# A change to a kernel

A Trainium2 kernel in Tile. Each change is traced through the code before it is run; then its result is given, and at the end why.

## The inputs

From the reference program:

~~~python
D_MODEL = 1024
BATCH = 1
SEQ = 256
DEPTH = 2
EPS = 1e-6
CHUNK = 64
CONV_K = 4
GDN_HEADS = 4
GDN_HEAD_DIM = 128
GDN_DIM = GDN_HEADS * GDN_HEAD_DIM
SSM_HEADS = 8
SSM_HEAD_DIM = 64
SSM_INNER = SSM_HEADS * SSM_HEAD_DIM
SSM_GROUPS = 2
SSM_STATE = 128
SSM_CONV_DIM = SSM_INNER + 2 * SSM_GROUPS * SSM_STATE
MLA_HEADS = 4
MLA_Q_LORA = 512
MLA_KV_LORA = 256
MLA_NOPE = 128
MLA_ROPE = 64
MLA_V = 128
MLA_DIM = MLA_HEADS * MLA_V
ROPE_THETA = 10000.0
Q_BLOCK = 128
N_BRANCH = 3
FFN_DIM = 2816
N_EXPERTS = 8
TOP_K = 2
EXPERT_DIM = 3584
MOE_BLOCK = 256
N_DENSE = (DEPTH + 1) // 2
N_MOE = DEPTH // 2
IN_SPLITS = (
    3 * GDN_DIM,
    GDN_DIM,
    GDN_HEADS,
    GDN_HEADS,
    SSM_INNER,
    SSM_CONV_DIM,
    SSM_HEADS,
    MLA_Q_LORA,
    MLA_KV_LORA,
    MLA_ROPE,
    N_BRANCH * D_MODEL,
)
IN_DIM = sum(IN_SPLITS)
kernel_name = 'hybrid_gdn_ssd_mla_moe_block'
~~~

The reference program's inputs, by name, type and shape:

~~~text
x: float32 [1, 256, 1024]
c: float32 [1, 1024]
positions: int32 [1, 256]
w_ada: float32 [2, 1024, 6144]
b_ada: float32 [2, 6144]
w_in: float32 [2, 1024, 7504]
gdn_conv_w: float32 [2, 4, 1536]
gdn_a_log: float32 [2, 4]
gdn_dt_bias: float32 [2, 4]
gdn_norm_w: float32 [2, 128]
ssm_conv_w: float32 [2, 4, 1024]
ssm_conv_b: float32 [2, 1024]
ssm_a_log: float32 [2, 8]
ssm_dt_bias: float32 [2, 8]
ssm_d: float32 [2, 8]
ssm_norm_w: float32 [2, 512]
mla_q_norm_w: float32 [2, 512]
mla_w_uq: float32 [2, 512, 768]
mla_kv_norm_w: float32 [2, 256]
mla_w_uk: float32 [2, 256, 512]
mla_w_uv: float32 [2, 256, 512]
w_branch_a: float32 [2, 512, 1024]
w_branch_b: float32 [2, 512, 1024]
w_branch_c: float32 [2, 512, 1024]
w_out: float32 [2, 1024, 1024]
ffn_w_gate: float32 [1, 1024, 2816]
ffn_w_up: float32 [1, 1024, 2816]
ffn_w_down: float32 [1, 2816, 1024]
moe_router: float32 [1, 1024, 8]
moe_w_gate: float32 [1, 8, 1024, 3584]
moe_w_up: float32 [1, 8, 1024, 3584]
moe_w_down: float32 [1, 8, 3584, 1024]
final_norm_w: float32 [1024]
~~~

## The kernel

This version passes the check below. Parts that the changes do not touch are left out, as marked.

~~~python
import math
from contextlib import ExitStack
import numpy as np
import concourse.bass as bass
import concourse.tile as tile
from concourse import mybir
from concourse._compat import with_exitstack
F32 = mybir.dt.float32
F32R = mybir.dt.float32r
I32 = mybir.dt.int32
U32 = mybir.dt.uint32
AF = mybir.ActivationFunctionType
OP = mybir.AluOpType
AX = mybir.AxisListType
PSUM = bass.MemoryType.PSUM
P = 128
D = 1024
S = 256
NT = S // P
KD = D // P
DEPTH = 2
FFN = 2816
NE = 8
ED = 3584
EPS = 1e-6
BIG = 1e30
C_ID, C_U, C_MASK, C_MQ, C_FREQ, C_IOTA, C_SU, C_LVL, C_LT0 = 0, 128, 256, 384, 512, 544, 673, 801, 1697
NCST = 1825
PP_GCONV, PP_SCONV, PP_SBIAS, PP_GNW, PP_SNW, PP_QNW, PP_KNW, PP_ALOG, PP_DTB, PP_SD, PP_BADA = (
    0, 48, 80, 88, 89, 93, 97, 99, 111, 123, 127)
NPP = 127 + 48
# ... lines 32 to 50 left out
def trunk_kernel(ctx, tc, a, out, dbg=None):
    nc = tc.nc
    V, A, G, T = nc.vector, nc.scalar, nc.gpsimd, nc.tensor
    dbg = dbg or {}
    cp = ctx.enter_context(tc.tile_pool(name="cp", bufs=1))
    wp = ctx.enter_context(tc.tile_pool(name="wp", bufs=2))
    pp = ctx.enter_context(tc.tile_pool(name="pp", bufs=2, space=PSUM))
    cst = cp.tile([P, NCST], F32, name="cst")
    cT = cp.tile([P, KD], F32, name="cT")
    nc.scalar.dma_start(cT, a["c"])
    nc.scalar.dma_start(cst[:, :C_U], a["consts"][:, :C_U])
    xs = cp.tile([P, NT, D], F32, name="xs")
# ... lines 63 to 65 left out
    for l in range(DEPTH):
        t = cp.tile([P, NPP], F32, name=f"pv{l}")
        nc.scalar.dma_start(t, a["params"][l])
        pv.append(t)
    rt = cp.tile([P, KD, NE], F32, name="rt")
    nc.scalar.dma_start(rt, a["moe_router"][0].rearrange("(k p) n -> p k n", p=P))
    pos = cp.tile([P, NT], I32, name="pos")
# ... lines 73 to 75 left out
    U = cst[:, C_U:C_U + P]
    mask = cst[:, C_MASK:C_MASK + P]
    maskq = cst[:, C_MQ:C_MQ + P]
    ones = cp.tile([P, P], F32, name="ones")
    G.memset(ones, 1.0)
    sc_c = cp.tile([P, KD], F32, name="sc_c")
    A.activation(sc_c, cT, AF.Silu)
    hpool = tc.tile_pool(name="hp", bufs=1)
    hp_ = hpool.__enter__()
    hh = hp_.tile([P, KD, S], F32R, name="hh")
    hl = hp_.tile([P, KD, S], F32R, name="hl")
    def bc(ap, n):
        return ap.unsqueeze(2).to_broadcast([ap.shape[0], ap.shape[1], n])
    def tap(name, ap):
        if name in dbg:
            nc.gpsimd.dma_start(dbg[name], ap)
    def mm(o, l, r, start, stop):
        T.matmul(o, l, r, start=start, stop=stop, skip_group_check=True)
    def mm3(o, lh, ll, rh, rl, start, stop):
        mm(o, lh, rh, start, False)
        mm(o, lh, rl, False, False)
        mm(o, ll, rh, False, stop)
    nsm = [0]
    def small(w, name, dt=F32, bufs=2):
        return cp.tile([P, w], dt, name=name, tag=name, bufs=bufs)
    def rsqrt(y, v, scale, post=1.0):
        n = v.shape[-1]
        d = small(n, f"rsq_d{n}")
        V.tensor_scalar(d, v, scale, EPS, op0=OP.mult, op1=OP.add)
        si = small(n, f"rsq_i{n}", I32)
        V.tensor_scalar(si, d.bitcast(I32), 1, None, op0=OP.arith_shift_right)
# ... lines 107 to 121 left out
    extra = {}
    turn = [0]
    def raw_tile():
        own, more = 3, extra.get("bufs", 0)
        i = turn[0] % (own + more)
        turn[0] += 1
        if i < own:
            return wp.tile([P, 2048], F32, name="raw", tag="raw", bufs=own)
        return extra["pool"].tile([P, 2048], F32, name="raw", tag="rawx", bufs=more)
    ahead = []
    def load_raw(src, k, n, raw=None):
        raw = raw_tile() if raw is None else raw
        nc.sync.dma_start(raw[:, :k * n].rearrange("p (k n) -> p k n", k=k),
                          src.rearrange("(k p) n -> p k n", p=P))
        return raw
    def chunk(src, k, n):
# ... lines 138 to 140 left out
        for k0 in range(0, k, step):
            m = min(step, k - k0) * n
            hi = wp.tile([P, 1024], F32R, name="whi", tag="whi", bufs=3)
            lo = wp.tile([P, 1024], F32R, name="wlo", tag="wlo", bufs=3)
# ... lines 145 to 151 left out
    def mmtile():
        return pp.tile([P, 512], F32, name="mmt", tag="mm", bufs=4)
    def trtile():
        return pp.tile([P, 512], F32, name="trt", tag="sm", bufs=3)
    def smtile():
        return pp.tile([P, 512], F32, name="smt", tag="sm", bufs=3)
    def sstile():
        return pp.tile([P, 512], F32, name="sst", tag="ss", bufs=1)
    modc = [cp.tile([P, 48], F32, name=f"modc{l}") for l in range(DEPTH)]
    def ada_chunk(l, j):
        acc = wp.tile([P, 512], F32, name="acc", tag="acc", bufs=2)
        for half in range(2):
            raw = load_raw(a["w_ada"][l, half * 512:(half + 1) * 512, j * 512:(j + 1) * 512], 4, 512)
            for k in range(4):
                w = raw[:, k * 512:(k + 1) * 512]
                s = sc_c[:, half * 4 + k:half * 4 + k + 1]
                if half == 0 and k == 0:
                    V.tensor_scalar(acc, w, s, None, op0=OP.mult)
                else:
                    V.scalar_tensor_tensor(acc, w, s, acc, op0=OP.mult, op1=OP.add)
        bcol = pv[l][:, PP_BADA + 4 * j:PP_BADA + 4 * j + 4]
        kind = j // 2
        ps = mmtile()
        for b in range(4):
            mm(ps[:, b:b + 1], acc[:, b * P:(b + 1) * P], ones[:, 0:1], True, True)
        m = modc[l][:, 4 * j:4 * j + 4]
        V.scalar_tensor_tensor(m, ps[:, :4], 1.0 if kind in (1, 4) else 0.0, bcol, op0=OP.add, op1=OP.add)
        if kind == 2:
            V.tensor_scalar(m, m, 0.5, None, op0=OP.mult)
    def mod_row(dst, l, kind, c):
        ps = smtile()
        for b in range(4):
            j = kind * 8 + c * 4 + b
            mm(ps[:, b * P:(b + 1) * P], modc[l][:, j:j + 1].to_broadcast([P, P]), ident, True, True)
        A.activation(dst, ps, AF.Copy)
    def transposes(src, nblk, evac, pst=trtile):
        for b0 in range(0, nblk, 2):
            ps = pst()
            nb = min(2, nblk - b0)
            for j in range(nb):
                for t in range(NT):
                    T.transpose(ps[:, j * S + t * P:j * S + (t + 1) * P], src(t, b0 + j), ident)
            for j in range(nb):
                evac(b0 + j, ps[:, j * S:(j + 1) * S])
    def rms_scale(junk):
        ss = small(2 * NT, "ss")
        for c in range(2):
            for t in range(NT):
                A.activation(junk(t, c), xs[:, t, c * 512:(c + 1) * 512], AF.Square,
                             accum_out=ss[:, c * NT + t:c * NT + t + 1])
        V.tensor_add(ss[:, :NT], ss[:, :NT], ss[:, NT:])
        rs = small(NT, "rs")
        rsqrt(rs, ss[:, :NT], 1.0 / D)
        return rs
    def rms_rows(xn):
        rs = rms_scale(lambda t, c: xn[t][c])
        for t in range(NT):
            for c in range(2):
                V.tensor_scalar(xn[t][c], xs[:, t, c * 512:(c + 1) * 512], rs[:, t:t + 1], None, op0=OP.mult)
# ... lines 211 to 215 left out
        def finish(b, tmp):
            A.activation(hh[:, b], tmp, AF.Copy)
            V.tensor_sub(hl[:, b], tmp, hh[:, b].bitcast(F32))
        if between is None:
            def evac(b, ps):
                tmp = wt()
                A.activation(tmp, ps, AF.Identity, scale=col(isc, b), bias=col(ish, b))
                finish(b, tmp)
# ... lines 224 to 232 left out
    cosT = cp.tile([P, NT, 32], F32, name="cosT")
    sinT = cp.tile([P, NT, 32], F32, name="sinT")
    def rope_tables(pool):
        pf = small(NT, "posf")
        V.tensor_copy(pf, pos)
        tmp = lambda name: pool.tile([P, NT, 32], F32, name=name, tag="w2k", bufs=16)
# ... lines 239 to 260 left out
    def softplus(dst, x, n, pool):
        t = lambda nm: pool.tile([P, n], F32, name="sp_" + nm, tag="sp_" + nm, bufs=1)
        ax = t("a")
        V.scalar_tensor_tensor(ax, x, -1.0, x, op0=OP.mult, op1=OP.max)
        V.tensor_scalar(ax, ax, 80.0, None, op0=OP.min)
        e = t("e")
        A.activation(e, ax, AF.Exp, scale=-1.0)
        d = t("d")
        V.tensor_scalar(d, e, 2.0, None, op0=OP.add)
# ... lines 270 to 278 left out
        V.scalar_tensor_tensor(p, p, 1.0, s, op0=OP.add, op1=OP.mult)
        V.tensor_scalar(dst, x, 0.0, None, op0=OP.max)
        V.scalar_tensor_tensor(dst, p, 2.0, dst, op0=OP.mult, op1=OP.add)
    def mixer(l, ada, before=None):
        with tc.tile_pool(name=f"mx{l}", bufs=1, reuse_waits="tile") as mp, \
                tc.tile_pool(name=f"mb{l}", bufs=1, reuse_waits="tile", side="right") as bp, \
                tc.tile_pool(name=f"mc{l}", bufs=1, reuse_waits="tile", side="right") as qp:
            w2n = 16
            def wg(name, dt=F32):
                return mp.tile([P, 512], dt, name=name, tag="w2k", bufs=w2n)
            def wm(name, dt=F32):
                return qp.tile([P, 512], dt, name=name, tag="wm", bufs=9)
            def wz(name, dt=F32):
                return qp.tile([P, 512], dt, name=name, tag="wz", bufs=4)
            def c1(name, dt=F32):
                return bp.tile([P, S], dt, name=name, tag="c1k", bufs=20)
            def cl(name, dt=F32):
                return bp.tile([P, S], dt, name=name, tag="cl", bufs=12)
# ... lines 297 to 299 left out
            def next_ada():
                if ada:
                    ada_chunk(*ada.pop(0))
# ... lines 303 to 331 left out
            def tok_chunk(col0, n, src=None):
                pss = [mmtile(), mmtile()]
                for half in range(2):
                    w = (win if src is None else src)[half * 512:(half + 1) * 512, col0:col0 + n]
                    hi, lo = chunk(w, 4, n)
                    for t in range(NT):
                        for k in range(4):
                            kk = half * 4 + k
                            mm3(pss[t][:, :n], hh[:, kk, t * P:(t + 1) * P], hl[:, kk, t * P:(t + 1) * P], hi[k],
                                lo[k], kk == 0, kk == KD - 1)
                return pss
            h4 = lambda x: x.rearrange("p (h n) -> p h n", h=4)
            yh, yl = {}, {}
            def put_y(br, b, ps, nw):
                yh[br, b] = (cl if br == 2 else c1)("yh", F32R)
                yl[br, b] = (cl if br == 2 else c1)("yl", F32R)
                A.activation(yh[br, b], ps, AF.Copy, scale=nw)
                V.scalar_tensor_tensor(yl[br, b], ps, nw, yh[br, b].bitcast(F32), op0=OP.mult, op1=OP.subtract)
            sz = {}
            def z_chunk(nm, c0):
                pss = tok_chunk(c0, 512)
                for t in range(NT):
                    sz[nm, t] = wz("sz")
                    A.activation(sz[nm, t], pss[t], AF.Silu)
# ... lines 356 to 360 left out
            krr = mp.tile([P, NT, 64], F32, name="krr")
            spx = mp.tile([P, NT, 16], F32, name="spx")
# ... lines 363 to 381 left out
            def put_lat(nm, b, ps, nw):
                th, tl = cl("lh", F32R), cl("ll", F32R)
                lat[nm, b] = (th, tl)
                A.activation(th, ps, AF.Copy, scale=nw)
                V.scalar_tensor_tensor(tl, ps, nw, th.bitcast(F32), op0=OP.mult, op1=OP.subtract)
# ... lines 387 to 428 left out
            def put_rope(b, ps):
                r = cl("ropeT")
                A.activation(r, ps, AF.Copy)
                ropeT.append(r)
# ... lines 433 to 459 left out
            PT = {}
# ... lines 461 to 504 left out
            sp = mp.tile([P, NT * 16], F32, name="sp")
            softplus(sp, spx.rearrange("p t n -> p (t n)"), NT * 16, mp)
            sp3 = sp.rearrange("p (t n) -> p t n", t=NT)
            nega = mp.tile([P, 12], F32, name="nega")
            A.activation(nega, par[:, PP_ALOG:PP_ALOG + 12], AF.Exp)
            gad = mp.tile([P, NT, 12], F32, name="gad")
            for t in range(NT):
                V.scalar_tensor_tensor(gad[:, t], sp3[:, t, :12], -1.0, nega, op0=OP.mult, op1=OP.mult)
            beta = mp.tile([P, NT, 4], F32, name="beta")
# ... lines 514 to 518 left out
            gc = mp.tile([P, 4, 12], F32, name="gc")
            V.tensor_copy(gc, psc[:, :48])
            eg = mp.tile([P, 4], F32, name="eg")
            A.activation(eg, gc[:, 1, :4], AF.Exp)
            neg_eg = mp.tile([P, 4], F32, name="neg_eg")
            V.tensor_scalar(neg_eg, eg, -1.0, None, op0=OP.mult)
            kdd = mp.tile([P, 12], F32, name="kdd")
            V.tensor_sub(kdd, gc[:, 2], gc[:, 0])
            kde = mp.tile([P, 4], F32, name="kde")
            A.activation(kde, kdd[:, :4], AF.Exp)
            def decay(t, c0, n, dst, pst=smtile):
                ps = pst()
                for h in range(n):
                    mm(ps[:, h * P:(h + 1) * P], gad[:, t, c0 + h:c0 + h + 1].to_broadcast([P, P]), U, True, True)
                for h in range(n):
                    V.scalar_tensor_tensor(dst[:, h * P:(h + 1) * P], ps[:, h * P:(h + 1) * P],
                                           gc[:, t, c0 + h:c0 + h + 1], mask, op0=OP.subtract, op1=OP.min)
                A.activation(dst, dst, AF.Exp)
                return ps
# ... lines 538 to 564 left out
            def ssm_x(t):
                ps = sstile()
                for b in range(4):
                    T.transpose(ps[:, b * P:(b + 1) * P], xbc[b][:, t * P:(t + 1) * P], ident)
                Xd.append(wm("X"))
                V.tensor_mul(h8(Xd[t]), h8(ps), bc(sp3[:, t, 4:12], 64))
            def ssm_cb(g):
                ps = sstile()
                for i, (s_, l_) in enumerate(((0, 0), (0, 1), (1, 1))):
                    mm(ps[:, i * P:(i + 1) * P], xbc[4 + g][:, s_ * P:(s_ + 1) * P], xbc[6 + g][:, l_ * P:(l_ + 1) * P],
                       True, True)
                cbs.append(wm("cb"))
                A.activation(cbs[g][:, :384], ps[:, :384], AF.Copy)
            def ssm_m(g, t):
                E = wm("Es")
# ... lines 580 to 622 left out
            def ssm_step():
                if stages:
                    f, *ar = stages.pop(0)
                    f(*ar)
# ... lines 627 to 645 left out
            E = []
# ... lines 647 to 759 left out
            tg = bp.tile([P, NT, 3 * D], F32, name="tg")
# ... lines 761 to 784 left out
            def evac(b, ps):
                A.activation(hh[:, b], ps, AF.Copy)
                V.tensor_sub(hl[:, b], ps, hh[:, b].bitcast(F32))
            transposes(lambda t, b: mg[t][b // 4][:, (b % 4) * P:(b % 4 + 1) * P], KD, evac)
            for c in range(2):
# ... lines 790 to 793 left out
                for t in range(NT):
                    tmp = wg("ot")
                    V.tensor_mul(tmp, pss[t], g1)
                    G.tensor_add(xs[:, t, cs], xs[:, t, cs], tmp)
            tap(f"x1_{l}", xs)
    def dense_ffn(l, ada):
        with tc.tile_pool(name=f"ff{l}", bufs=1, reuse_waits="tile") as fp:
            make_hT(lambda name: fp.tile([P, 512], F32, name=name, tag="w2k", bufs=4),
                    lambda: fp.tile([P, S], F32, name="htmp", tag="cl", bufs=2), l, 3, 4)
            KF = FFN // P
            ah = fp.tile([P, KF, S], F32R, name="ah")
            al = fp.tile([P, KF, S], F32R, name="al")
            for c0 in range(0, FFN, 512):
                n = min(512, FFN - c0)
                res = []
                for nm in ("ffn_w_gate", "ffn_w_up"):
                    pss = [mmtile(), mmtile()]
                    for half in range(2):
                        hi, lo = chunk(a[nm][0, half * 512:(half + 1) * 512, c0:c0 + n], 4, n)
                        for t in range(NT):
                            for k in range(4):
                                kk = half * 4 + k
                                mm3(pss[t][:, :n], hh[:, kk, t * P:(t + 1) * P], hl[:, kk, t * P:(t + 1) * P], hi[k],
                                    lo[k], kk == 0, kk == KD - 1)
                    res.append(pss)
                acts = []
                for t in range(NT):
                    sg = fp.tile([P, 512], F32, name="sg", tag="sg", bufs=4)
                    A.activation(sg[:, :n], res[0][t][:, :n], AF.Silu)
                    V.tensor_mul(sg[:, :n], sg[:, :n], res[1][t][:, :n])
                    acts.append(sg)
                def evac(b, ps):
                    kk = c0 // P + b
                    A.activation(ah[:, kk], ps, AF.Copy)
                    V.tensor_sub(al[:, kk], ps, ah[:, kk].bitcast(F32))
                transposes(lambda t, b: acts[t][:, b * P:(b + 1) * P], n // P, evac)
# ... lines 830 to 832 left out
            for k0 in range(0, KF, 2):
                hi, lo = chunk(a["ffn_w_down"][0, k0 * P:(k0 + 2) * P, :], 2, D)
                for t in range(NT):
                    for k in range(2):
                        kk = k0 + k
                        for c in range(2):
                            cs = slice(c * 512, (c + 1) * 512)
                            mm3(pss[t][c], ah[:, kk, t * P:(t + 1) * P], al[:, kk, t * P:(t + 1) * P], hi[k][:, cs],
                                lo[k][:, cs], kk == 0, kk == KF - 1)
                if ada and k0 % 4 == 2:
                    ada_chunk(*ada.pop(0))
            while ada:
                ada_chunk(*ada.pop(0))
            for c in range(2):
                cs = slice(c * 512, (c + 1) * 512)
                g2 = fp.tile([P, 512], F32, name="g2", tag="g2", bufs=2)
                mod_row(g2, l, 5, c)
                for t in range(NT):
                    tmp = fp.tile([P, 512], F32, name="sg", tag="sg", bufs=4)
                    V.tensor_mul(tmp, pss[t][c], g2)
                    G.tensor_add(xs[:, t, cs], xs[:, t, cs], tmp)
            tap(f"x2_{l}", xs)
    def moe_src(nm, e):
        return a[nm][0, e] if isinstance(e, int) else a[nm][0, bass.ds(e, 1)].rearrange("o k n -> (o k) n")
    def gate_up(e, c):
        return [moe_src(nm, e)[half * 512:(half + 1) * 512, c * 512:(c + 1) * 512]
                for nm in ("moe_w_gate", "moe_w_up") for half in range(2)]
    NSHOT = 5
    def shot(pool, name, dt=F32):
        return pool.tile([P, 2048], dt, name=name, tag="shot", bufs=NSHOT)
    def moe(l):
        with tc.tile_pool(name=f"mw{l}", bufs=1, reuse_waits="tile", side="right") as xp, \
                tc.tile_pool(name=f"mo{l}", bufs=1, reuse_waits="tile") as mp:
            extra.update(pool=xp, bufs=4)
            srcs = [w for c in range(3) for w in gate_up(0, c)]
            ahead.extend(load_raw(w, 4, 512, shot(xp, "raw") if i < NSHOT else None) for i, w in enumerate(srcs))
            h2 = [mp.tile([P, NT, D], F32R, name="h2", tag="h2", bufs=2) for _ in range(2)]
            slot = mp.tile([P, NT, NE], F32, name="slot")
            wsel = mp.tile([P, NT, NE], F32, name="wsel")
            yac = mp.tile([P, NT, D], F32, name="yac")
            ovi = mp.tile([P, 4], I32, name="ovi")
            ovs = mp.tile([P, 3, 2, NT], F32, name="ovs")
            with tc.tile_pool(name=f"mr{l}", bufs=1, reuse_waits="tile") as rp:
                weights = route(l, rp, h2, slot, wsel, ovi, ovs)
                G.memset(yac, 0.0)
                weights()
            with tc.tile_pool(name=f"me{l}", bufs=1, reuse_waits="tile") as ep:
                add = lambda t, cs, ps: V.tensor_add(yac[:, t, cs], yac[:, t, cs], ps)
                pick = lambda e: (lambda t: slot[:, t, e:e + 1], lambda t: wsel[:, t, e:e + 1])
                for e in range(NE - 1):
                    expert(l, e, ep, xp, h2, *pick(e), add)
                overflow(l, ep, xp, h2, add, ovi, ovs)
                rows = {}
                def before_down():
                    g2 = rows["g2"] = mp.tile([P, NT, D], F32, name="g2", tag="h2", bufs=2)
                    for c in range(2):
                        mod_row(g2[:, 0, c * 512:(c + 1) * 512], l, 5, c)
                    nc.scalar.dma_start(g2[:, 1], a["final_w"])
                    for t in range(NT):
                        for c in range(2):
                            cs = slice(c * 512, (c + 1) * 512)
                            G.tensor_mul(yac[:, t, cs], yac[:, t, cs], g2[:, 0, cs])
                            G.tensor_add(xs[:, t, cs], xs[:, t, cs], yac[:, t, cs])
                def add_last(t, cs, ps):
                    V.tensor_mul(yac[:, t, cs], ps, rows["g2"][:, 0, cs])
                    V.tensor_add(xs[:, t, cs], xs[:, t, cs], yac[:, t, cs])
                expert(l, NE - 1, ep, xp, h2, *pick(NE - 1), add_last, before_down)
                o = mp.tile([P, NT, D], F32, name="o", tag="h2", bufs=2)
                rs = rms_scale(lambda t, c: o[:, t, c * 512:(c + 1) * 512])
                for t in range(NT):
                    for c in range(2):
                        cs = slice(c * 512, (c + 1) * 512)
                        V.scalar_tensor_tensor(o[:, t, cs], xs[:, t, cs], rs[:, t:t + 1], rows["g2"][:, 1, cs],
                                               op0=OP.mult, op1=OP.mult)
                        nc.sync.dma_start(out[t * P:(t + 1) * P, cs], o[:, t, cs])
            extra.clear()
    def route(l, rp, h2, slot, wsel, ovi, ovs):
        iota = cst[:, C_IOTA:C_IOTA + P]
        shc = lambda k: modc[l][:, 24 + k:25 + k]
        psb = smtile()
        for k in range(KD):
            mm(psb[:, :NE], shc(k).to_broadcast([P, P]), rt[:, k], k == 0, k == KD - 1)
        base = rp.tile([P, NE], F32, name="base")
        V.tensor_copy(base, psb[:, :NE])
        V.tensor_mul(rt, rt, bc(modc[l][:, 32:40], NE))
        junk = rp.tile([P, 512], F32, name="junk", tag="junk", bufs=2)
        rs = rms_scale(lambda t, c: junk)
        lg = sstile()
        for t in range(NT):
            xT = rp.tile([P, D], F32, name="xT", tag="xT", bufs=2)
            for c in range(2):
                ps = trtile()
                for b in range(4):
                    T.transpose(ps[:, b * P:(b + 1) * P], xs[:, t, (c * 4 + b) * P:(c * 4 + b + 1) * P], ident)
                A.activation(xT[:, c * 512:(c + 1) * 512], ps, AF.Copy)
            for k in range(KD):
                mm(lg[:, t * NE:(t + 1) * NE], xT[:, k * P:(k + 1) * P], rt[:, k], k == 0, k == KD - 1)
        lgs = rp.tile([P, NT, NE], F32, name="lgs")
        for t in range(NT):
            V.scalar_tensor_tensor(lgs[:, t], lg[:, t * NE:(t + 1) * NE], rs[:, t:t + 1], base, op0=OP.mult, op1=OP.add)
        tap("logits", lgs)
        for t in range(NT):
            A.activation(h2[0][:, t], xs[:, t], AF.Copy, scale=rs[:, t:t + 1])
        m8 = rp.tile([P, NT, 8], F32, name="m8")
        i8 = rp.tile([P, NT, 8], U32, name="i8")
# ... lines 938 to 941 left out
        i2 = rp.tile([P, NT, 2], F32, name="i2")
        V.tensor_copy(i2, i8[:, :, :2])
        oh = rp.tile([P, NT, 2, NE], F32, name="oh")
        V.tensor_tensor(oh.rearrange("p t j n -> p (t j) n"), iota[:, :NE].unsqueeze(1).to_broadcast([P, 2 * NT, NE]),
                        bc(i2.rearrange("p t j -> p (t j)"), NE), op=OP.is_equal)
        sel = rp.tile([P, NT, NE], F32, name="sel")
        V.tensor_add(sel, oh[:, :, 0], oh[:, :, 1])
        ps = sstile()
        mm(ps[:, 0:NE], cst[:, C_SU:C_SU + P], sel[:, 0], True, True)
        mm(ps[:, NE:2 * NE], cst[:, C_SU:C_SU + P], sel[:, 1], True, False)
        mm(ps[:, NE:2 * NE], ones, sel[:, 0], False, True)
        V.scalar_tensor_tensor(slot.rearrange("p t n -> p (t n)"), ps[:, :2 * NE], 1.0,
                               sel.rearrange("p t n -> p (t n)"), op0=OP.add, op1=OP.mult)
        def weights():
            for t in range(NT):
                V.scalar_tensor_tensor(h2[1][:, t], xs[:, t], rs[:, t:t + 1], h2[0][:, t].bitcast(F32), op0=OP.mult,
                                       op1=OP.subtract)
            e2 = rp.tile([P, NT], F32, name="e2")
            V.tensor_sub(e2, m8[:, :, 1], m8[:, :, 0])
            A.activation(e2, e2, AF.Exp)
            w = rp.tile([P, 2, NT], F32, name="w")
            V.tensor_scalar(w[:, 0], e2, 1.0, None, op0=OP.add)
            V.reciprocal(w[:, 0], w[:, 0])
            V.tensor_mul(w[:, 1], e2, w[:, 0])
            for t in range(NT):
                V.tensor_scalar(wsel[:, t], oh[:, t, 0], w[:, 0, t:t + 1], None, op0=OP.mult)
                V.scalar_tensor_tensor(wsel[:, t], oh[:, t, 1], w[:, 1, t:t + 1], wsel[:, t], op0=OP.mult, op1=OP.add)
            mm(ps[:, 2 * NE:3 * NE], ones, sel[:, 0], True, False)
            mm(ps[:, 2 * NE:3 * NE], ones, sel[:, 1], False, True)
            over = rp.tile([P, NE], F32, name="over")
            V.tensor_scalar(over, ps[:, 2 * NE:3 * NE], float(P), None, op0=OP.is_gt)
            rank = rp.tile([P, NE], F32, name="rank")
            G.memset(rank[:, 0:1], 0.0)
            for e in range(1, NE):
                G.tensor_add(rank[:, e:e + 1], rank[:, e - 1:e], over[:, e - 1:e])
            ovf = rp.tile([P, 4], F32, name="ovf")
            V.tensor_reduce(ovf[:, 0:1], over, axis=AX.X, op=OP.add)
            tmp8 = rp.tile([P, NE], F32, name="tmp8", tag="tmp8", bufs=2)
            for r in range(3):
                ohr = rp.tile([P, NE], F32, name="ohr", tag="ohr", bufs=2)
                V.scalar_tensor_tensor(ohr, rank, float(r), over, op0=OP.is_equal, op1=OP.mult)
                V.tensor_mul(tmp8, ohr, iota[:, :NE])
                V.tensor_reduce(ovf[:, r + 1:r + 2], tmp8, axis=AX.X, op=OP.add)
                for t in range(NT):
                    V.tensor_mul(tmp8, ohr, slot[:, t])
                    V.tensor_reduce(ovs[:, r, 0, t:t + 1], tmp8, axis=AX.X, op=OP.add)
                    V.tensor_mul(tmp8, ohr, wsel[:, t])
                    V.tensor_reduce(ovs[:, r, 1, t:t + 1], tmp8, axis=AX.X, op=OP.add)
                V.tensor_scalar(ovs[:, r, 0], ovs[:, r, 0], -float(P), None, op0=OP.add)
            V.tensor_copy(ovi, ovf)
        return weights
    def expert(l, e, ep, xp, h2, slot, wsel, add, before_down=None):
        Pm = ep.tile([P, NT, P], F32R, name="Pm", tag="Pm", bufs=2)
        for t in range(NT):
            V.tensor_scalar(Pm[:, t], cst[:, C_IOTA + 1:C_IOTA + P + 1], slot(t), None, op0=OP.is_equal)
        xh = ep.tile([P, KD, P], F32R, name="xh", tag="xh", bufs=2)
        xl = ep.tile([P, KD, P], F32R, name="xl", tag="xl", bufs=2)
        for k0 in range(0, KD, 4):
            ps = trtile()
            for k in range(4):
                for i in range(2):
                    for t in range(NT):
                        mm(ps[:, k * P:(k + 1) * P], h2[i][:, t, (k0 + k) * P:(k0 + k + 1) * P], Pm[:, t],
                           i == 0 and t == 0, i == 1 and t == NT - 1)
            tmp = ep.tile([P, 512], F32, name="sg", tag="sg", bufs=2)
            for k in range(4):
                A.activation(tmp[:, k * P:(k + 1) * P], ps[:, k * P:(k + 1) * P], AF.Identity,
                             scale=modc[l][:, 32 + k0 + k:33 + k0 + k], bias=modc[l][:, 24 + k0 + k:25 + k0 + k])
            fl = lambda x: x[:, k0:k0 + 4].rearrange("p k n -> p (k n)")
            A.activation(fl(xh), tmp, AF.Copy)
            V.tensor_sub(fl(xl), tmp, fl(xh).bitcast(F32))
        pst = trtile()
        for t in range(NT):
            T.transpose(pst[:, t * P:(t + 1) * P], Pm[:, t].bitcast(F32), ident)
        for t in range(NT):
            mm(pst[:, 256:257], Pm[:, t].bitcast(F32), wsel(t), t == 0, t == NT - 1)
        PTm = ep.tile([P, S], F32R, name="PTm", tag="PTm", bufs=2)
        V.tensor_copy(PTm, pst[:, :S])
        ws = small(1, "ws")
        V.tensor_copy(ws, pst[:, 256:257])
        act = []
        for c in range(ED // 512):
            pss = []
            srcs = gate_up(e, c)
            for i in range(2):
                ps = mmtile()
                for half in range(2):
                    hi, lo = chunk(srcs[2 * i + half], 4, 512)
                    for k in range(4):
                        kk = half * 4 + k
                        mm3(ps, xh[:, kk], xl[:, kk], hi[k], lo[k], kk == 0, kk == KD - 1)
                pss.append(ps)
            sg = ep.tile([P, 512], F32, name="sg", tag="sg", bufs=2)
            A.activation(sg, pss[0], AF.Silu)
            V.tensor_mul(sg, sg, pss[1])
            ps = trtile()
            for b in range(4):
                T.transpose(ps[:, b * P:(b + 1) * P], sg[:, b * P:(b + 1) * P], ident)
            if c % 2 == 0:
                two = shot(xp, "act", F32R)
            ah, al = two[:, c % 2 * 1024:c % 2 * 1024 + 512], two[:, c % 2 * 1024 + 512:c % 2 * 1024 + 1024]
            A.activation(ah, ps, AF.Copy)
            V.tensor_sub(al, ps, ah.bitcast(F32))
            act.append((ah, al))
        if before_down is not None:
            before_down()
        pss = [mmtile(), mmtile()]
        KE = ED // P
        for k0 in range(0, KE, 2):
            hi, lo = chunk(moe_src("moe_w_down", e)[k0 * P:(k0 + 2) * P, :], 2, D)
            for k in range(2):
                kk = k0 + k
                ah, al = act[kk // 4]
                bs = slice((kk % 4) * P, (kk % 4 + 1) * P)
                for c in range(2):
                    cs = slice(c * 512, (c + 1) * 512)
                    mm3(pss[c], ah[:, bs], al[:, bs], hi[k][:, cs], lo[k][:, cs], kk == 0, kk == KE - 1)
        for c in range(2):
            cs = slice(c * 512, (c + 1) * 512)
            yh = ep.tile([P, 512], F32R, name="yh", tag="yh", bufs=2)
            yl = ep.tile([P, 512], F32R, name="yl", tag="yl", bufs=2)
            A.activation(yh, pss[c], AF.Copy, scale=ws)
            V.scalar_tensor_tensor(yl, pss[c], ws, yh.bitcast(F32), op0=OP.mult, op1=OP.subtract)
            for t in range(NT):
                ps = smtile()
                mm(ps, PTm[:, t * P:(t + 1) * P], yh, True, False)
                mm(ps, PTm[:, t * P:(t + 1) * P], yl, False, True)
                add(t, cs, ps)
    def overflow(l, ep, xp, h2, add, ovi, ovs):
        n = nc.values_load(ovi[0:1, 0:1], min_val=0, max_val=3)
        with tc.For_i(0, n, 1) as r:
            e = nc.sync.value_load(ovi[0:1, bass.ds(r + 1, 1)], min_val=0, max_val=NE - 1)
            expert(l, e, ep, xp, h2, lambda t: ovs[:, bass.ds(r, 1), 0, t], lambda t: ovs[:, bass.ds(r, 1), 1, t], add)
    def first(pool):
        for j in range(4):
            ada_chunk(0, j)
        rope_tables(pool)
    stop = dbg.get("stop", 9)
    ada = [(0, j) for j in range(4, 12)]
# ... lines 1081 to 1083 left out
    if stop <= 1:
        return hpool.__exit__(None, None, None)
    dense_ffn(0, [(1, j) for j in range(6)])
    if stop <= 2:
        return hpool.__exit__(None, None, None)
    ada = [(1, j) for j in range(6, 12)]
    mixer(1, ada)
    hpool.__exit__(None, None, None)
    if stop <= 3:
        return
    moe(1)
def pack(inputs):
    g = {k: np.asarray(v) for k, v in inputs.items()}
    o = {}
    L = DEPTH
# ... lines 1099 to 1102 left out
    o["params"] = f(np.concatenate([
        taps(g["gdn_conv_w"]), taps(g["ssm_conv_w"]), col(g["ssm_conv_b"]), col(g["gdn_norm_w"]),
        col(g["ssm_norm_w"]), col(g["mla_q_norm_w"]), col(g["mla_kv_norm_w"]),
        rep(g["gdn_a_log"]), rep(g["ssm_a_log"]), rep(g["gdn_dt_bias"]), rep(g["ssm_dt_bias"]), col(np.repeat(g["ssm_d"], 64, axis=1)),
        col(g["b_ada"])], axis=2))
    w = g["w_in"]
    o["w_in"] = f(w)
    o["w_small"] = f(np.concatenate([w[:, :, 4112:4432], w[:, :, 2048:2052], w[:, :, 3592:3600], w[:, :, 2052:2056]],
                                    axis=2))
    uq = g["mla_w_uq"].reshape(L, 512, 4, 192)
    o["w_uq"] = f(np.concatenate([uq[..., :128].reshape(L, 512, 512), uq[..., 128:].reshape(L, 512, 256)], axis=2))
    o["x"] = f(g["x"].reshape(S, D))
    o["c"] = f(g["c"].reshape(KD, P).T)
    o["positions"] = f(g["positions"].reshape(NT, P).T)
    o["final_w"] = f(np.broadcast_to(g["final_norm_w"][None], (P, D)))
    o["consts"] = const_table()
    for n in ("w_ada", "mla_w_uk", "mla_w_uv", "w_branch_a", "w_branch_b", "w_branch_c", "w_out", "ffn_w_gate",
              "ffn_w_up", "ffn_w_down", "moe_router", "moe_w_gate", "moe_w_up", "moe_w_down"):
        o[n] = f(g[n])
    return o
def kernel(**inputs):
    import concourse.bacc as bacc
    from concourse.bass_utils import run_bass_kernel_spmd as run
    nc = bacc.Bacc("TRN2", target_bir_lowering=False, num_devices=1)
    arrays, aps = {}, {}
    for n, v in pack(inputs).items():
        arrays[f"in_{n}_dram"] = v
        aps[n] = nc.dram_tensor(f"in_{n}_dram", v.shape, mybir.dt.from_np(v.dtype), kind="ExternalInput").ap()
    o = nc.dram_tensor("out_0_dram", (S, D), F32, kind="ExternalOutput").ap()
    with tile.TileContext(nc) as tc:
        trunk_kernel(tc, aps, o)
    r = run(nc, [arrays], core_ids=[0])
    return r.results[0]["out_0_dram"].reshape(1, S, D)
~~~

## The check

Each version is built for the chip and then run in the instruction-level simulator with its race detector on. The run must end, and the outputs must be finite and agree with the reference within bounds. A version can fail by a data race, a semaphore race, a deadlock, NaN or inf, wrong values, a read of memory that it has not written, or a refusal by the build. The simulator fills memory that was never written with NaN and refuses most reads of bytes that still belong to an earlier tile. Tile gives a tile its slot at its first write; tiles of one tag take their slots in the order in which the code first writes them, while other ready work may be reordered; a deadlock over slots is found when the kernel is built. The race detector takes semaphore waits and drains, with what follows from them, as order. Queue order serves between TensorE's matmuls and transposes, except in the row-tile case below; on another engine it does not order a compute instruction's write after an earlier compute instruction's read, whatever the distance. It also counts as data races, when nothing orders them, two engines on one PSUM bank and 32-partition quadrant, reads included; two matmuls from different row tiles of one tiling mode into one bank and quadrant; and two Pool instructions in which different Q7 cores both read or both write the same 16 partitions, the cores being counted from each operand's start partition. A wait on an engine's compute instruction covers its earlier compute instructions. Most reads of SBUF or PSUM bytes last written under another tensor's name are refused, padding included.

## Change 1, to the kernel above

~~~diff
--- before.py
+++ after.py
@@ -857,56 +857,58 @@
     def gate_up(e, c):
         return [moe_src(nm, e)[half * 512:(half + 1) * 512, c * 512:(c + 1) * 512]
                 for nm in ("moe_w_gate", "moe_w_up") for half in range(2)]
-    NSHOT = 5
+    NSHOT = 4
     def shot(pool, name, dt=F32):
         return pool.tile([P, 2048], dt, name=name, tag="shot", bufs=NSHOT)
     def moe(l):
         with tc.tile_pool(name=f"mw{l}", bufs=1, reuse_waits="tile", side="right") as xp, \
                 tc.tile_pool(name=f"mo{l}", bufs=1, reuse_waits="tile") as mp:
-            extra.update(pool=xp, bufs=4)
-            srcs = [w for c in range(3) for w in gate_up(0, c)]
+            extra.update(pool=xp, bufs=6)
+            srcs = [w for c in range(4) for w in gate_up(0, c)][:NSHOT + 9]
             ahead.extend(load_raw(w, 4, 512, shot(xp, "raw") if i < NSHOT else None) for i, w in enumerate(srcs))
             h2 = [mp.tile([P, NT, D], F32R, name="h2", tag="h2", bufs=2) for _ in range(2)]
             slot = mp.tile([P, NT, NE], F32, name="slot")
             wsel = mp.tile([P, NT, NE], F32, name="wsel")
-            yac = mp.tile([P, NT, D], F32, name="yac")
+            sel = mp.tile([P, NT, NE], F32, name="sel")
             ovi = mp.tile([P, 4], I32, name="ovi")
             ovs = mp.tile([P, 3, 2, NT], F32, name="ovs")
             with tc.tile_pool(name=f"mr{l}", bufs=1, reuse_waits="tile") as rp:
-                weights = route(l, rp, h2, slot, wsel, ovi, ovs)
-                G.memset(yac, 0.0)
+                weights = route(l, rp, h2, slot, wsel, sel)
+                Pm = choose(mp, lambda t: slot[:, t, 0:1])
                 weights()
             with tc.tile_pool(name=f"me{l}", bufs=1, reuse_waits="tile") as ep:
-                add = lambda t, cs, ps: V.tensor_add(yac[:, t, cs], yac[:, t, cs], ps)
                 pick = lambda e: (lambda t: slot[:, t, e:e + 1], lambda t: wsel[:, t, e:e + 1])
-                for e in range(NE - 1):
-                    expert(l, e, ep, xp, h2, *pick(e), add)
-                overflow(l, ep, xp, h2, add, ovi, ovs)
-                rows = {}
-                def before_down():
-                    g2 = rows["g2"] = mp.tile([P, NT, D], F32, name="g2", tag="h2", bufs=2)
-                    for c in range(2):
-                        mod_row(g2[:, 0, c * 512:(c + 1) * 512], l, 5, c)
-                    nc.scalar.dma_start(g2[:, 1], a["final_w"])
-                    for t in range(NT):
-                        for c in range(2):
-                            cs = slice(c * 512, (c + 1) * 512)
-                            G.tensor_mul(yac[:, t, cs], yac[:, t, cs], g2[:, 0, cs])
-                            G.tensor_add(xs[:, t, cs], xs[:, t, cs], yac[:, t, cs])
-                def add_last(t, cs, ps):
-                    V.tensor_mul(yac[:, t, cs], ps, rows["g2"][:, 0, cs])
-                    V.tensor_add(xs[:, t, cs], xs[:, t, cs], yac[:, t, cs])
-                expert(l, NE - 1, ep, xp, h2, *pick(NE - 1), add_last, before_down)
+                g2 = []
+                def after_first(c):
+                    if c == 0:
+                        for i in range(2):
+                            g2.append(wp.tile([P, 512], F32, name="acc", tag="acc", bufs=2))
+                            mod_row(g2[i], l, 5, i)
+                    if c == 1:
+                        overflow_data(ep, slot, wsel, sel, ovi, ovs)
+                for e in range(NE):
+                    if e:
+                        Pm = choose(mp, lambda t: slot[:, t, e:e + 1])
+                    expert(l, e, ep, xp, h2, Pm, lambda t: wsel[:, t, e:e + 1], g2, after_first if e == 0 else None)
+                fw = load_raw(a["final_w"], 1, D)
+                overflow(l, mp, ep, xp, h2, g2, ovi, ovs)
                 o = mp.tile([P, NT, D], F32, name="o", tag="h2", bufs=2)
+                f = mp.tile([P, NT, D], F32, name="f", tag="h2", bufs=2)
                 rs = rms_scale(lambda t, c: o[:, t, c * 512:(c + 1) * 512])
                 for t in range(NT):
                     for c in range(2):
                         cs = slice(c * 512, (c + 1) * 512)
-                        V.scalar_tensor_tensor(o[:, t, cs], xs[:, t, cs], rs[:, t:t + 1], rows["g2"][:, 1, cs],
-                                               op0=OP.mult, op1=OP.mult)
+                        G.tensor_mul(f[:, t, cs], xs[:, t, cs], fw[:, cs])
+                for t in range(NT):
+                    for c in range(2):
+                        cs = slice(c * 512, (c + 1) * 512)
+                        if c:
+                            V.tensor_scalar(o[:, t, cs], f[:, t, cs], rs[:, t:t + 1], None, op0=OP.mult)
+                        else:
+                            A.activation(o[:, t, cs], f[:, t, cs], AF.Copy, scale=rs[:, t:t + 1])
                         nc.sync.dma_start(out[t * P:(t + 1) * P, cs], o[:, t, cs])
             extra.clear()
-    def route(l, rp, h2, slot, wsel, ovi, ovs):
+    def route(l, rp, h2, slot, wsel, sel):
         iota = cst[:, C_IOTA:C_IOTA + P]
         shc = lambda k: modc[l][:, 24 + k:25 + k]
         psb = smtile()
@@ -944,7 +946,6 @@
         oh = rp.tile([P, NT, 2, NE], F32, name="oh")
         V.tensor_tensor(oh.rearrange("p t j n -> p (t j) n"), iota[:, :NE].unsqueeze(1).to_broadcast([P, 2 * NT, NE]),
                         bc(i2.rearrange("p t j -> p (t j)"), NE), op=OP.is_equal)
-        sel = rp.tile([P, NT, NE], F32, name="sel")
         V.tensor_add(sel, oh[:, :, 0], oh[:, :, 1])
         ps = sstile()
         mm(ps[:, 0:NE], cst[:, C_SU:C_SU + P], sel[:, 0], True, True)
@@ -952,10 +953,10 @@
         mm(ps[:, NE:2 * NE], ones, sel[:, 0], False, True)
         V.scalar_tensor_tensor(slot.rearrange("p t n -> p (t n)"), ps[:, :2 * NE], 1.0,
                                sel.rearrange("p t n -> p (t n)"), op0=OP.add, op1=OP.mult)
+        for t in range(NT):
+            V.scalar_tensor_tensor(h2[1][:, t], xs[:, t], rs[:, t:t + 1], h2[0][:, t].bitcast(F32), op0=OP.mult,
+                                   op1=OP.subtract)
         def weights():
-            for t in range(NT):
-                V.scalar_tensor_tensor(h2[1][:, t], xs[:, t], rs[:, t:t + 1], h2[0][:, t].bitcast(F32), op0=OP.mult,
-                                       op1=OP.subtract)
             e2 = rp.tile([P, NT], F32, name="e2")
             V.tensor_sub(e2, m8[:, :, 1], m8[:, :, 0])
             A.activation(e2, e2, AF.Exp)
@@ -966,34 +967,39 @@
             for t in range(NT):
                 V.tensor_scalar(wsel[:, t], oh[:, t, 0], w[:, 0, t:t + 1], None, op0=OP.mult)
                 V.scalar_tensor_tensor(wsel[:, t], oh[:, t, 1], w[:, 1, t:t + 1], wsel[:, t], op0=OP.mult, op1=OP.add)
-            mm(ps[:, 2 * NE:3 * NE], ones, sel[:, 0], True, False)
-            mm(ps[:, 2 * NE:3 * NE], ones, sel[:, 1], False, True)
-            over = rp.tile([P, NE], F32, name="over")
-            V.tensor_scalar(over, ps[:, 2 * NE:3 * NE], float(P), None, op0=OP.is_gt)
-            rank = rp.tile([P, NE], F32, name="rank")
-            G.memset(rank[:, 0:1], 0.0)
-            for e in range(1, NE):
-                G.tensor_add(rank[:, e:e + 1], rank[:, e - 1:e], over[:, e - 1:e])
-            ovf = rp.tile([P, 4], F32, name="ovf")
-            V.tensor_reduce(ovf[:, 0:1], over, axis=AX.X, op=OP.add)
-            tmp8 = rp.tile([P, NE], F32, name="tmp8", tag="tmp8", bufs=2)
-            for r in range(3):
-                ohr = rp.tile([P, NE], F32, name="ohr", tag="ohr", bufs=2)
-                V.scalar_tensor_tensor(ohr, rank, float(r), over, op0=OP.is_equal, op1=OP.mult)
-                V.tensor_mul(tmp8, ohr, iota[:, :NE])
-                V.tensor_reduce(ovf[:, r + 1:r + 2], tmp8, axis=AX.X, op=OP.add)
-                for t in range(NT):
-                    V.tensor_mul(tmp8, ohr, slot[:, t])
-                    V.tensor_reduce(ovs[:, r, 0, t:t + 1], tmp8, axis=AX.X, op=OP.add)
-                    V.tensor_mul(tmp8, ohr, wsel[:, t])
-                    V.tensor_reduce(ovs[:, r, 1, t:t + 1], tmp8, axis=AX.X, op=OP.add)
-                V.tensor_scalar(ovs[:, r, 0], ovs[:, r, 0], -float(P), None, op0=OP.add)
-            V.tensor_copy(ovi, ovf)
         return weights
-    def expert(l, e, ep, xp, h2, slot, wsel, add, before_down=None):
-        Pm = ep.tile([P, NT, P], F32R, name="Pm", tag="Pm", bufs=2)
+    def overflow_data(rp, slot, wsel, sel, ovi, ovs):
+        iota = cst[:, C_IOTA:C_IOTA + P]
+        ps = sstile()
+        mm(ps[:, :NE], ones, sel[:, 0], True, False)
+        mm(ps[:, :NE], ones, sel[:, 1], False, True)
+        over = rp.tile([P, NE], F32, name="over")
+        V.tensor_scalar(over, ps[:, :NE], float(P), None, op0=OP.is_gt)
+        rank = rp.tile([P, NE], F32, name="rank")
+        G.memset(rank[:, 0:1], 0.0)
+        for e in range(1, NE):
+            G.tensor_add(rank[:, e:e + 1], rank[:, e - 1:e], over[:, e - 1:e])
+        ovf = rp.tile([P, 4], F32, name="ovf")
+        V.tensor_reduce(ovf[:, 0:1], over, axis=AX.X, op=OP.add)
+        tmp8 = rp.tile([P, NE], F32, name="tmp8", tag="tmp8", bufs=2)
+        for r in range(3):
+            ohr = rp.tile([P, NE], F32, name="ohr", tag="ohr", bufs=2)
+            V.scalar_tensor_tensor(ohr, rank, float(r), over, op0=OP.is_equal, op1=OP.mult)
+            V.tensor_mul(tmp8, ohr, iota[:, :NE])
+            V.tensor_reduce(ovf[:, r + 1:r + 2], tmp8, axis=AX.X, op=OP.add)
+            for t in range(NT):
+                V.tensor_mul(tmp8, ohr, slot[:, t])
+                V.tensor_reduce(ovs[:, r, 0, t:t + 1], tmp8, axis=AX.X, op=OP.add)
+                V.tensor_mul(tmp8, ohr, wsel[:, t])
+                V.tensor_reduce(ovs[:, r, 1, t:t + 1], tmp8, axis=AX.X, op=OP.add)
+            V.tensor_scalar(ovs[:, r, 0], ovs[:, r, 0], -float(P), None, op0=OP.add)
+        V.tensor_copy(ovi, ovf)
+    def choose(mp, slot):
+        Pm = mp.tile([P, NT, P], F32R, name="Pm", tag="Pm", bufs=2)
         for t in range(NT):
             V.tensor_scalar(Pm[:, t], cst[:, C_IOTA + 1:C_IOTA + P + 1], slot(t), None, op0=OP.is_equal)
+        return Pm
+    def expert(l, e, ep, xp, h2, Pm, wsel, g2, after=None):
         xh = ep.tile([P, KD, P], F32R, name="xh", tag="xh", bufs=2)
         xl = ep.tile([P, KD, P], F32R, name="xl", tag="xl", bufs=2)
         for k0 in range(0, KD, 4):
@@ -1043,8 +1049,8 @@
             A.activation(ah, ps, AF.Copy)
             V.tensor_sub(al, ps, ah.bitcast(F32))
             act.append((ah, al))
-        if before_down is not None:
-            before_down()
+            if after is not None:
+                after(c)
         pss = [mmtile(), mmtile()]
         KE = ED // P
         for k0 in range(0, KE, 2):
@@ -1058,20 +1064,23 @@
                     mm3(pss[c], ah[:, bs], al[:, bs], hi[k][:, cs], lo[k][:, cs], kk == 0, kk == KE - 1)
         for c in range(2):
             cs = slice(c * 512, (c + 1) * 512)
+            y = ep.tile([P, 512], F32, name="sg", tag="sg", bufs=2)
+            V.scalar_tensor_tensor(y, pss[c], ws, g2[c], op0=OP.mult, op1=OP.mult)
             yh = ep.tile([P, 512], F32R, name="yh", tag="yh", bufs=2)
             yl = ep.tile([P, 512], F32R, name="yl", tag="yl", bufs=2)
-            A.activation(yh, pss[c], AF.Copy, scale=ws)
-            V.scalar_tensor_tensor(yl, pss[c], ws, yh.bitcast(F32), op0=OP.mult, op1=OP.subtract)
+            A.activation(yh, y, AF.Copy)
+            V.tensor_sub(yl, y, yh.bitcast(F32))
             for t in range(NT):
                 ps = smtile()
                 mm(ps, PTm[:, t * P:(t + 1) * P], yh, True, False)
                 mm(ps, PTm[:, t * P:(t + 1) * P], yl, False, True)
-                add(t, cs, ps)
-    def overflow(l, ep, xp, h2, add, ovi, ovs):
+                V.tensor_add(xs[:, t, cs], xs[:, t, cs], ps)
+    def overflow(l, mp, ep, xp, h2, g2, ovi, ovs):
         n = nc.values_load(ovi[0:1, 0:1], min_val=0, max_val=3)
         with tc.For_i(0, n, 1) as r:
             e = nc.sync.value_load(ovi[0:1, bass.ds(r + 1, 1)], min_val=0, max_val=NE - 1)
-            expert(l, e, ep, xp, h2, lambda t: ovs[:, bass.ds(r, 1), 0, t], lambda t: ovs[:, bass.ds(r, 1), 1, t], add)
+            Pm = choose(mp, lambda t: ovs[:, bass.ds(r, 1), 0, t])
+            expert(l, e, ep, xp, h2, Pm, lambda t: ovs[:, bass.ds(r, 1), 1, t], g2)
     def first(pool):
         for j in range(4):
             ada_chunk(0, j)
~~~

### Trace

1. The hunks, in order.
- `NSHOT` 5 to 4: tag `shot` in `xp`, [P, 2048] fp32, 8 KiB a slot.
- `extra` bufs 4 to 6 (tag `rawx`); the prefetch list grows from 12 to 13 loads.
- `yac` is removed, `sel` moves from `rp` to `mp`, and `choose` builds `Pm` in `mp` between `route` and `weights()`.
- `g2` becomes two [P, 512] tiles of tag `acc` in `wp`, written in `after_first(0)`; `overflow_data` runs in `after_first(1)`.
- All eight experts run before `overflow`; `fw = load_raw(a["final_w"], 1, D)` is issued before the loop.
- The tail has a new tile `f` (tag `h2`), and `o` is written by ScalarE or VectorE.
- `route`: the `h2[1]` write moves out of `weights`; the counting code moves to `overflow_data` with its own `sstile()`.
- `expert`: takes `Pm`, scales by `ws` and `g2[c]` into `y` (tag `sg`), adds into `xs`.
- `overflow`: calls `choose` in the loop.

2. Do 13 prefetches fit the slots? Loads i = 0..3 take the four `shot` slots. Loads i = 4..12 call `raw_tile()` nine times with `own + more` = 9, so nine consecutive turns hit every residue once: three `raw`, six `rawx`. Before, seven loads met a ring of 7. The order is gate h0, gate h1, up h0, up h1 per c, so i = 12 is gate h0 of c = 3, the order in which `expert` calls `chunk`. The lines of `chunk` that consume `ahead` are left out. The counts match exactly.

3. Do four `shot` slots serve the `act` tiles? `ED // 512` = 7 chunks, and `two` is allocated at c = 0, 2, 4, 6: four tiles live until the down projection. For e = 0 the first write of `two` at c = 0 depends on both gate and up of c = 0, which consumed all four `shot` raws. For the next expert, `two` at c = 0 waits for the previous down matmuls kk = 0..7, which depend on nothing later. Four slots, four live tiles: no cycle.

4. Space. `xp` goes from 5 + 4 = 9 slots to 4 + 6 = 10, plus 8 KiB. `mp` loses `yac` (2 × 1024 × 4 = 8 KiB), gains `Pm` (2 × 1 KiB) and `sel` (64 B). `ep` loses `Pm` and gains the small tiles of `overflow_data`. The `rp` phase grows by about 2 KiB, the `ep` phase by a few hundred bytes plus padding. The total cannot be formed from the printed lines.

5. What does `load_raw(a["final_w"], 1, D)` move? `final_w` is packed as (P, D). `src.rearrange("(k p) n -> p k n", p=P)` gives [128, 1, 1024], and the destination `raw[:, :1024]` is viewed the same way. The tail reads `fw[:, cs]` for columns 0..1023, all written by that DMA.

6. Can `fw` stay live across the loop? It holds one slot of `raw` or `rawx` from before `For_i` until the `G.tensor_mul` after it. The body calls `chunk` 7 × 4 + 14 = 42 times. Should `fw` sit in `raw`, the body has 2 of those 3 slots; in `rawx`, 5 of 6. Each raw in the body is loaded and then split into `whi`/`wlo` at once, so its release depends only on earlier loads and matmuls. A load that waits for a slot waits on a split that is already able to run. The shallower ring lowers prefetch depth and forms no cycle. `h2` and `g2` also cross the loop, in tags the body does not allocate.

7. Tag `acc` for `g2`. Both slots are held from expert 0 through the loop. The last `ada_chunk` belongs to `mixer(1, ada)`, and `moe` calls none, so no third `acc` tile asks for a slot. `mod_row(g2[i], l, 5, i)` writes all 512 columns, broadcast to every partition, from `modc[l]` columns 40..47. It is traced at c = 0 of expert 0, ahead of the first read `g2[c]` in that expert's epilogue. Its `smtile()` is evacuated at once; the `sm` ring holds only the transposes' tile beside it.

8. Does adding into `xs` early overwrite data that routing still reads? Readers of `xs` in `route` are `rms_scale`, the transposes, `h2[0]` and `h2[1]`. All are traced before the first `V.tensor_add(xs[:, t, cs], xs[:, t, cs], ps)`, so Tile orders the write after them. The experts take their input from `h2`, not from `xs`. `weights()` now reads only `m8` and `oh`.

9. The arithmetic. Before: xs + g2 · Σ PTmᵀ(ws · down). After: xs + Σ PTmᵀ(ws · g2 · down). `g2` varies only along the free dimension and is equal on all partitions, so it commutes with the scatter over slots. An empty slot has `ws` = 0 and a zero row of `PTm`; its `pss` is finite, since the input is the bias alone. The tail computes (xs · fw) · rs, the same product. The operands are legal: `y` has one PSUM input `pss[c]`, as has the add into `xs`; the Trainium skill, PSUM — Partial Sum Buffer, allows VectorE one tensor input from PSUM. `G.tensor_mul` touches SBUF only.

10. Tag `sg` with `y`. Two slots: `tmp` twice, `sg` seven times, `y` twice per expert, each dead after its copy, subtraction or transposes. `y` at c = 0 waits at most on the transposes of chunk 5, long issued before the down matmuls it reads.

11. `overflow_data`. `sstile()` has one bank; the tile of `route` is last read by the `slot` instruction, so it is released. The first matmul has `start=True` on columns 0..7 and the second adds. `sel` lives in `mp` and outlasts `rp`; `wsel` is written in `weights()`. `ovi` and `ovs` are fully written before `overflow`. The Pool chain on `rank` starts every operand at partition 0, so each core keeps its own 16 partitions, and Tile adds the waits.

12. `Pm` across scopes. Expert 0's `Pm` is written in `mp` while `rp` is open and read in `ep`'s scope. Experts 1..7 alternate over two slots, and the lambdas use `e` during the same trip. In the loop, slot values minus 128 match 1..128 only for overflow tokens. Expert 7 before the loop changes only the order of sums.

13. `o` and `f` take the two `h2` slots once the loop's reads end. `o` is first written by the Square junk, `f` by Pool. Each block of `o` is rewritten after `rs`, which depends on all four Squares, so the VectorE write follows ScalarE's junk through a wait. Each store reads one finished block.

14. No fault follows from the printed lines. The riskiest new access is the read of `fw[:, cs]` after the loop from a ring the loop also uses; it is closed by `own, more = 3, ...` with 6 extra, which leaves the body at least two slots per tag. A slot deadlock there, or the small growth in space, is the remaining risk. The version should pass.

Verdict before the run: it passes the check (chance of passing: 77 in 100).

### Result

The version deadlocked.

~~~text
DeadlockException: Deadlock detected!
Tile raw_17549 (needed by I-17398, BassTileLoopBlock from kernel.py::1080) is waiting for a slot of tag 'rawx' of pool 'mw1' (bufs=6); only 1 of that tag's slots is held (by raw_17382), but this control-flow block can't start until as many are free as its body uses.
If the tiles on a line above must be live at the same time, raise bufs= for their tag or give some of them another tag.
  line 1141, in kernel: with tile.TileContext(nc) as tc:
~~~

## Trying a fix

The message says that the block I-17398, the loop in `overflow`, cannot start until as many `rawx` slots are free as its body uses. `bufs=6` is the count of tag `rawx` and one slot is held, by `raw_17382`. The body calls `chunk` 7 × 4 + 14 = 42 times, and `raw_tile()` sends six of every nine turns to `rawx`, so it uses all six. The holder is almost certainly `fw`: change 1 issues `fw = load_raw(a["final_w"], 1, D)` before the loop and reads it after. The block waits for `fw`, and the last reader of `fw` waits for the block. Step 6 wrongly reckoned with five slots. The repair must leave both rings empty at loop entry; loading `fw` after `overflow` does, without the 4 KiB of a separate tile.

~~~diff
--- before.py
+++ after.py
@@ -891,6 +891,6 @@
                         Pm = choose(mp, lambda t: slot[:, t, e:e + 1])
                     expert(l, e, ep, xp, h2, Pm, lambda t: wsel[:, t, e:e + 1], g2, after_first if e == 0 else None)
+                overflow(l, mp, ep, xp, h2, g2, ovi, ovs)
                 fw = load_raw(a["final_w"], 1, D)
-                overflow(l, mp, ep, xp, h2, g2, ovi, ovs)
                 o = mp.tile([P, NT, D], F32, name="o", tag="h2", bufs=2)
                 f = mp.tile([P, NT, D], F32, name="f", tag="h2", bufs=2)
~~~

All raw tiles made before the loop have their last reads there, so `raw` and `rawx` can both empty. The other tiles held across it, `g2` in `acc` and `h2` among them, use tags the body never requests, and the earlier `Pm` is dead. After the loop `fw` takes one released slot, and Tile orders the `G.tensor_mul` reads after its load. Space is unchanged. What remains is a fault hidden behind the deadlock, in the new tail or epilogue, which seems unlikely. Chance of passing: 88 in 100.

The patched version passed the check.

The run bears out the cause: with `fw` loaded after `overflow`, the build completes and the check passes; the patched version was not run on a chip. That each `chunk` call takes one ring tile, and with it the count of six `rawx` slots used by the body, rests on left-out lines. The patch cures the fault for the check. It gives up issuing the `final_w` load before the loop; a separate tile would keep that.

## Why change 1 failed

The deciding rule comes from the message: a control-flow block starts only when as many slots of a tag are free as its body uses for the tiles that it allocates, however early the tiles inside could be released. A tile held across the loop that the body does not use, like `fw`, therefore may not share a tag whose slots the body uses in full.

Before the change, `final_w` went into `g2[:, 1]`, a tile of tag `h2` written after `overflow`, so it held no ring slot across the loop.

On a chip. The build stops while the instructions are being ordered, so no program exists and nothing reaches a chip.

The trace in hindsight. Step 6 asked the right question and closed it wrongly: "The shallower ring lowers prefetch depth and forms no cycle." It assumed that a tile inside the body takes any free slot as it would in unrolled code, without checking how a `For_i` block obtains its slots. The step itself noted that `h2` and `g2` cross the loop "in tags the body does not allocate", which left `fw` as the exception and should have weighed toward a slot deadlock. Step 14 repeated the error: "at least two slots per tag" closes nothing under the block rule, though it did name a slot deadlock there as a remaining risk. The patched version passes without a change to the slot counts, so the 13 prefetches of step 2 and the four `shot` slots of step 3 hold.

To carry over. When a change allocates a tile before a `tc.For_i` and reads it after the loop, check whether the loop body allocates tiles of the same tag. The slots held across the loop by tiles that the body does not use and the slots that the body uses must together not exceed `bufs` for that tag. If the body uses all of them, the block cannot start while even one is held by a tile that the body does not use.
